# A change to a kernel

A Trainium2 kernel in Tile. Each change is traced through the code before it is run; then its result is given, and at the end why.

## The inputs

From the reference program:

~~~python
D_MODEL = 2048
BATCH = 1
SEQ = 512
DEPTH = 1
DEC_BATCH = 8
DEC_SEQ = 1
PAST_LEN = 2048
PAGE_SIZE = 128
N_META = 16
HG_WIDTH = D_MODEL // 2
AT_WIDTH = D_MODEL - HG_WIDTH
HG_DK = 128
HG_DV = 128
HG_HEADS = HG_WIDTH // HG_DV
HG_KW = HG_HEADS * HG_DK
AT_DQK = 64
AT_DV = 2 * AT_DQK
AT_HEADS = AT_WIDTH // AT_DV
AT_QKW = AT_HEADS * 2 * AT_DQK
N_BUCKETS = 32
MAX_DISTANCE = 128
MAX_EXACT = N_BUCKETS // 2
CHUNK = 64
Q_BLOCK = 128
RMS_EPS = 1e-6
NEG_INF = -1e30
PROJ_WIDTHS = [HG_KW, HG_KW, HG_WIDTH, HG_WIDTH, AT_QKW, AT_QKW, AT_WIDTH, AT_WIDTH]
D_IN = sum(PROJ_WIDTHS)
SPLIT_OFFSETS = [int(v) for v in np.cumsum(PROJ_WIDTHS)[:-1]]
kernel_name = "hymba_hgrn2_diffattn_decode_step"
_drawn_inputs = setup_inputs
def setup_inputs(seed: int = 0) -> dict:
    key = jax.random.key(seed)
    ks = jax.random.split(key, 16)
    n_pages = PAST_LEN // PAGE_SIZE
    n_phys = (5 * DEC_BATCH * n_pages + 3) // 4
    perm = jax.random.permutation(ks[5], n_phys)[:DEC_BATCH * n_pages]
    page_table = perm.reshape(DEC_BATCH, n_pages).astype(jnp.int32)
    f32 = jnp.float32
    return {
        "x_prompt": jax.random.normal(ks[0], (BATCH, SEQ, D_MODEL), f32),
        "x_sample": jax.random.normal(ks[1], (DEC_BATCH, DEC_SEQ, D_MODEL), f32),
        "cache_k": jax.random.normal(ks[2], (DEPTH, n_phys, PAGE_SIZE, AT_HEADS, 2 * AT_DQK), f32),
        "cache_v": jax.random.normal(ks[3], (DEPTH, n_phys, PAGE_SIZE, AT_HEADS, AT_DV), f32),
        "state_hgrn": 0.3 * jax.random.normal(ks[4], (DEPTH, DEC_BATCH, HG_HEADS, HG_DK, HG_DV), f32),
        "page_table": page_table,
        "meta_tokens": jax.random.normal(ks[6], (N_META, D_MODEL), f32),
        "rel_bias": 0.1 * jax.random.normal(ks[7], (N_BUCKETS, AT_HEADS), f32),
        "hgrn_lb": 0.1 * jax.random.normal(ks[8], (DEPTH + 1, HG_KW), f32),
        "norm_g": 1.0 + 0.02 * jax.random.normal(ks[9], (DEPTH, D_MODEL), f32),
        "w_in": jax.random.normal(ks[10], (DEPTH, D_MODEL, D_IN), f32) * D_MODEL ** -0.5,
        "hgrn_norm_g": 1.0 + 0.02 * jax.random.normal(ks[11], (DEPTH, HG_DV), f32),
        "diff_norm_g": 1.0 + 0.02 * jax.random.normal(ks[12], (DEPTH, AT_DV), f32),
        "diff_lambda": 0.1 * jax.random.normal(ks[13], (DEPTH, 4, AT_DQK), f32),
        "w_out": jax.random.normal(ks[14], (DEPTH, D_MODEL, D_MODEL), f32) * D_MODEL ** -0.5,
        "final_norm_g": 1.0 + 0.02 * jax.random.normal(ks[15], (D_MODEL,), f32),
    }
def setup_inputs(seed=0):
    import zlib
    import numpy as np
    out = dict(_drawn_inputs(seed))
    spreads = {}
    factors = {'rel_bias': 2.863,
     'hgrn_norm_g': 6.319,
     'diff_norm_g': 8.0,
     'diff_lambda': 8.0,
     'final_norm_g': 2.722}
    for name, (base, spread) in spreads.items():
        noise = np.random.default_rng([zlib.crc32(name.encode()), seed]).standard_normal(out[name].shape)
        drawn = base * np.exp(spread * noise) if base else spread * noise
        out[name] = __import__('jax').numpy.asarray(drawn.astype(out[name].dtype))
    for name, factor in factors.items():
        out[name] = (out[name] * factor).astype(out[name].dtype)
    return out
~~~

## The kernel

This version passes the check below. Parts that the changes do not touch are left out, as marked.

~~~python
import math
from contextlib import ExitStack
import numpy as np
import concourse.bass as bass
import concourse.tile as tile
from concourse import mybir
from concourse._compat import with_exitstack
F32 = mybir.dt.float32
F32R = mybir.dt.float32r
U32 = mybir.dt.uint32
I32 = mybir.dt.int32
AF = mybir.ActivationFunctionType
ALU = mybir.AluOpType
AX = mybir.AxisListType
P = 128
D = 2048
KC = D // P
# ... lines 18 to 27 stand in the diff
CHUNK = 64
EPS = 1e-6
NEG = -1e30
LAM_INIT = 0.8 - 0.6 * math.exp(-0.3 * 0)
W = 656
def rel_bucket(n):
    n = np.maximum(n, 0)
    nl = np.maximum(n, 16).astype(np.float32)
    large = 16 + (np.log(nl / np.float32(16)) / np.float32(math.log(128 / 16)) * np.float32(16)).astype(np.int32)
    return np.where(n < 16, n, np.minimum(large, 31))
def shape_constants():
# ... lines 39 to 49 stand in the diff
    far = np.full(P, rel_bucket(np.array(129)))
    near = rel_bucket(P - np.arange(P))
    new = np.zeros(P, np.int64)
# ... lines 53 to 60 stand in the diff
    def __init__(self, eng, clock, name):
        self.eng, self.clock, self.name = eng, clock, name
    def __getattr__(self, op):
        f = getattr(self.eng, op)
        def call(*a, **k):
            r = f(*a, **k)
            ap = a[0] if a else k["out"]
            if op == "tensor_reduce":
                ap = a[1]
            n = ap.free_size()
            if self.name == "pe":
# ... lines 72 to 77 stand in the diff
            return r
        return call
# ... lines 80 to 82 left out
def layer_kernel(ctx: ExitStack, tc: tile.TileContext, A):
    nc = tc.nc
    PSUM = bass.MemoryType.PSUM
    cp = ctx.enter_context(tc.tile_pool(name="const", bufs=1))
    big = ctx.enter_context(tc.tile_pool(name="big", bufs=1))
    wp = ctx.enter_context(tc.tile_pool(name="wp", bufs=2))
    mp = ctx.enter_context(tc.tile_pool(name="mp", bufs=1))
    sm = ctx.enter_context(tc.tile_pool(name="sm", bufs=2))
    psd = ctx.enter_context(tc.tile_pool(name="psd", bufs=3, space=PSUM))
    pst = ctx.enter_context(tc.tile_pool(name="pst", bufs=2, space=PSUM))
# ... lines 93 to 101 stand in the diff
        return pst.tile([P, 512], F32, name=name, tag="tp")
    def sc(name):
# ... lines 104 to 140 stand in the diff
    LEAD = 3
    def win(o):
# ... lines 143 to 149 stand in the diff
        blocks.append((f"ak{h}", win(AK + h), hk_))
    for h in range(H):
        blocks.append((f"av{h}", win(AV + h), hk_))
# ... lines 153 to 164 left out
    NB = len(blocks)
    raws, parts, psums = {}, {}, {}
    def load_raw(i):
        b, z = divmod(i, 2)
        if b < NB:
            raws[i] = wp.tile([P, KC // 2, P], F32, name="raw", tag="raw", bufs=3)
            load(out=raws[i], in_=blocks[b][1][z * D // 2:(z + 1) * D // 2, :].rearrange("(k p) n -> p k n", p=P))
    def split(u):
        if u >= NB * NG:
            return
        b, g = divmod(u, NG)
        i, z = divmod(u, NG // 2)
        raw = raws[i][:, z * GK:(z + 1) * GK, :]
        hi = wp.tile([P, GK, P], F32R, name="hi", tag="hi", bufs=4)
        lo = wp.tile([P, GK, P], F32R, name="lo", tag="lo", bufs=4)
        S.copy(hi, raw)
        (V if lo_on_dve(b, g) else G).tensor_tensor(lo, raw, hi.bitcast(F32), op=ALU.subtract)
        parts[u] = (hi, lo)
        if z == NG // 2 - 1:
# ... lines 184 to 239 stand in the diff
    lb = cp.tile([P, H], F32, name="lb")
    lb1 = cp.tile([P, H], F32, name="lb1")
    bm = cp.tile([P, 3, H], F32, name="bm")
    bdec = cp.tile([P, NPG, 2 * H], F32, name="bdec")
# ... lines 244 to 250 stand in the diff
        S.activation(dsum, dsum, AF.Exp)
        V.tensor_tensor(nlam, dsum[:, 1:2], dsum[:, 0:1], op=ALU.subtract)
# ... lines 253 to 259 stand in the diff
        V.tensor_tensor(lbm, lbe[:, 0, :], lbe[:, 1, :], op=ALU.add)
        V.reciprocal(lbm, lbm)
        V.tensor_tensor(lb, lbe[:, 0, :], lbm, op=ALU.mult)
        V.tensor_scalar(lb1, lb, -1.0, 1.0, op0=ALU.mult, op1=ALU.add)
        brow = hw.tile([H, W], F32, name="brow", tag="brow")
        for c0, c1 in ((0, 512), (512, W)):
# ... lines 266 to 268 left out
        load(out=rowd, in_=brow)
# ... lines 270 to 272 left out
        for i in range(3):
            T.matmul(t[:, i * H:(i + 1) * H], oh[:, OF + i * P:OF + (i + 1) * P], relb, start=True, stop=True)
        V.tensor_copy(bm.rearrange("p m h -> p (m h)"), t[:, :3 * H])
        for c in range(2):
# ... lines 277 to 282 stand in the diff
    mid = ctx.enter_context(ExitStack())
    hw = mid.enter_context(tc.tile_pool(name="hw", bufs=1))
    aq = mp.tile([P, H, CQ], F32, name="aq")
    ak = [None] * H
    hgm = [None] * H
    akS = cp.tile([P, NS, H], F32, name="akS")
    avS = cp.tile([P, NS, H], F32, name="avS")
# ... lines 290 to 298 left out
    slot = [0]
    flags = {}
# ... lines 301 to 303 left out
        flags[name] = slot[0]
    def spawn(gen, *after):
        threads.append([gen, list(after), 0])
# ... lines 307 to 318 left out
        return ran
    def fill():
# ... lines 321 to 338 stand in the diff
        while len(loaded) < min(upto, len(steps)):
            kind, s, g = steps[len(loaded)]
# ... lines 341 to 343 left out
            i = s * NPG + g
            t = pg.tile([P, H * P], F32, name="pgt", tag="pg", bufs=NPB)
# ... lines 346 to 365 stand in the diff
                spawn(softmax_dec(s), "snew")
        else:
# ... lines 368 to 379 stand in the diff
        load_pages(i + 1 + AHEAD)
        return True
# ... lines 382 to 384 left out
        V.tensor_tensor(scp, scp, bdec, op=ALU.add)
# ... lines 386 to 394 left out
        t2 = tp("t_mb")
# ... lines 396 to 402 left out
        t3 = tp("t_sum")
# ... lines 404 to 407 left out
        c1 = cf.rearrange("p (h c) -> p h c", c=2)[:, :, 1]
        V.tensor_scalar(c1, c1, nlam, None, op0=ALU.mult)
# ... lines 410 to 414 left out
        ws[s] = w
# ... lines 416 to 423 left out
    def decode_q():
        for b in range(2):
            qs = hw.tile([NS, 512], F32, name="qs", tag="t3", bufs=2)
# ... lines 427 to 433 stand in the diff
        yield
    def decode_snew():
# ... lines 436 to 446 left out
    def to_tok(src, h, name, tag, dst, dst_s):
        t = tp("t_" + name)
# ... lines 449 to 468 stand in the diff
            sq = hw.tile([P, 512], F32, name="sq", tag="t6")[:, :n]
        S.activation(sq, o, AF.Square)
# ... lines 471 to 474 left out
        S.activation(sq, sq, AF.Exp, scale=-0.5)
        yield
        fill()
        V.scalar_tensor_tensor(o, o, g, sq, op0=ALU.mult, op1=ALU.mult)
    avs = {}
    def attn_head(h):
        av = avs[h]
# ... lines 482 to 505 stand in the diff
    def attn():
        live = {}
        for n in range(4 * H + 3):
            h, j = divmod(n, 4)
            if n < 4 * H and j == 0:
                if f"head{h}" not in flags or flags[f"head{h}"] >= slot[0]:
                    yield f"head{h}"
                head = heads[h]
            i3, i2, i1 = live.get(n - 3), live.get(n - 2), live.get(n - 1)
# ... lines 515 to 523 stand in the diff
                    spawn(norm_chain(aq[:, a["h"], 0:SEQ], SEQ, gat, "ra"), f"attn{a['h']}")
                del live[n - 3]
            if i2:
                a, jj = i2["head"], i2["j"]
                L2 = (jj + 1) * P
                t = tp("t_w")
# ... lines 530 to 576 stand in the diff
        return hw.tile([P, CK], F32, name=n, tag=tag, bufs=bufs)
# ... lines 578 to 612 stand in the diff
        vkm = sm.tile([NM, 2, P], F32, name="vkm", bufs=1)
        S.copy(vkm.rearrange("p a d -> p (a d)"), t[:NM, P:3 * P])
        vtok = hw.tile([P, 4, P], F32, name="hvtok", tag="t5", bufs=2)
        S.copy(vtok.rearrange("p j d -> p (j d)"), vt)
        yield
        sd = pg.tile([P, NS, P], F32, name="sd", tag="pg", bufs=NPB)
        load(out=sd, in_=A["state_hgrn"][0, :, h].rearrange("s k v -> k s v"))
        vb = pg.tile([P, NS, P], F32, name="vb", tag="pg", bufs=NPB)
# ... lines 621 to 627 stand in the diff
        S.copy(ktok.rearrange("p j d -> p (j d)"), kt)
        st = sm.tile([P, P], F32, name="st", tag="st", bufs=5)
        S.copy(st, t[:, 0:P])
        yield f"hq{h}"
# ... lines 632 to 639 stand in the diff
                am, s0, s1, jj = prev
                op = psv.tile([P, 512], F32, name="ho", tag="pv")
                T.matmul(op[:, :P], vtok[:, jj, :], am, start=True, stop=False)
                q0 = jj * P
# ... lines 644 to 652 stand in the diff
            if prev:
                S.copy(o[:, jj * P:(jj + 1) * P], op[:, :P])
            prev = None
# ... lines 656 to 662 stand in the diff
                st = sm.tile([P, P], F32, name="st", tag="st", bufs=5)
                V.scalar_tensor_tensor(st, s1, eb[:, q0 + P - 1:q0 + P], u1[:, :P], op0=ALU.mult, op1=ALU.add)
                prev = (am, s0, s1, j)
            if j == 0:
# ... lines 667 to 676 stand in the diff
                S.copy(oSh[:, h, :], t[:, 0:NS])
            yield
        flag(f"hgrn{h}")
        yield from norm_chain(o[:, 0:SEQ], SEQ, ghg, "rh")
# ... lines 681 to 687 stand in the diff
        flag(name)
        if kind == "aq":
            evac(ps, aq[:, h, :], name)
            if h == H - 1:
                spawn(decode_q(), name)
# ... lines 693 to 699 stand in the diff
        elif kind == "av":
            avs[h] = hw.tile([P, CK], F32, name="av", tag="t0", bufs=1)
# ... lines 702 to 711 left out
        elif kind == "hi":
            hvs[h] = tl("hv", "t3", 2)
            evac(ps, hvs[h], name)
# ... lines 715 to 751 stand in the diff
        for o, g, gs, k0 in ((oSh.rearrange("p h s -> p (h s)"), ghg, gSh, 0), (oSa.rearrange("p s h -> p (s h)"), gat, gSa, H)):
            sq = sm.tile([P, NS * H], F32, name="sqs", bufs=1)
# ... lines 754 to 763 stand in the diff
    QW = D // NQ
# ... lines 765 to 809 left out
    def out_end(p):
# ... lines 811 to 833 left out
        else:
            V.tensor_scalar(xsm[0], xsm[0], r[:NS, 2:3], None, op0=ALU.mult)
            V.tensor_scalar(xsm[1][:, 0:QW], xsm[1][:, 0:QW], r[:NS, 2:3], None, op0=ALU.mult)
            V.scalar_tensor_tensor(xsm[1][:, QW:], xsm[1][:, QW:], r[:NS, 2:3], gl[:NS], op0=ALU.mult, op1=ALU.mult)
# ... lines 838 to 844 stand in the diff
            while any(f"hnorm{h}" not in flags for h in range(H)):
# ... lines 846 to 878 left out
    last = {}
    for ins in list(nc.cur_bb.bb.instructions):
        e = ins.engine
        if e in last:
            tc.add_manual_dep(ins, last[e].name, mybir.DependencyInfo(mybir.DependencyClass.NoSync, mybir.DependencyReason.DATA),
                              reason="order of issue")
        last[e] = ins
# ... lines 886 to 906 left out
~~~

## The check

Each version is built for the chip and then run in the instruction-level simulator with its race detector on. The run must end, and the outputs must be finite and agree with the reference within bounds. A version can fail by a data race, a semaphore race, a deadlock, NaN or inf, wrong values, a read of memory that it has not written, or a refusal by the build. The simulator fills memory that was never written with NaN and refuses most reads of bytes that still belong to an earlier tile. Tile gives a tile its slot at its first write; tiles of one tag take their slots in the order in which the code first writes them, while other ready work may be reordered; a deadlock over slots is found when the kernel is built.

## Change 1, to the kernel above

~~~diff
--- before.py
+++ after.py
@@ -18,10 +18,11 @@
 SEQ = 512
 NS = 8
 NM = 16
+CK = NM + SEQ + NS
+CQ = SEQ + NS
 S0 = SEQ
-M0 = SEQ + NS
-CQ = SEQ + NS
-CK = SEQ + NS + NM
+K0 = NM + SEQ
+NKEY = NM + SEQ
 H = 8
 NPG = 16
 NPHYS = 160
@@ -39,11 +40,11 @@
     ident = np.eye(P, dtype=np.float32)
     t = np.arange(P)
     pair = ((t[:, None] // CHUNK == t[None, :] // CHUNK) & (t[:, None] <= t[None, :])).astype(np.float32)
-    ones = np.ones((P, P), np.float32)
     scan = np.ones((P, CK), np.float32)
-    scan[:, 0:SEQ:CHUNK] = 0.0
-    scan[:, S0:M0 + 1] = 0.0
-    cst = np.concatenate([ident, pair, ones, scan], axis=1)
+    scan[:, 0] = 0.0
+    scan[:, NM:K0:CHUNK] = 0.0
+    scan[:, K0:] = 0.0
+    cst = np.concatenate([ident, pair, scan], axis=1)
     x = np.arange(W)
     dist = 400 - np.where(x < 528, x, x - W)
     strip = np.where(dist >= 0, rel_bucket(dist), 32)
@@ -53,8 +54,6 @@
     cols = np.concatenate([strip, far, near, new])
     oh = (np.arange(33)[:, None] == cols[None, :]).astype(np.float32)
     return cst, oh
-CI, CP_, CO, CS = 0, P, 2 * P, 3 * P
-NCST = 3 * P + CK
 OF = W
 NOH = W + 3 * P
 class Counted:
@@ -72,6 +71,8 @@
                 t = 0.11 if op == "transpose" else n * (1 if ap_dtype(a[1]) == F32R else 4) / 2400 + 0.004
             elif self.name == "dve":
                 t = 0.065 + n / 960 + (0.06 if op in ("scalar_tensor_tensor", "tensor_tensor_reduce") else 0)
+            elif self.name == "act":
+                t = 0.18 + n / 1400
             else:
                 t = 0.0
             self.clock[self.name] += t
@@ -93,9 +94,13 @@
     pss = ctx.enter_context(tc.tile_pool(name="pss", bufs=2, space=PSUM))
     psv = ctx.enter_context(tc.tile_pool(name="psv", bufs=1, space=PSUM))
     dr = ctx.enter_context(tc.tile_pool(name="dr", bufs=1, space=bass.MemoryType.DRAM))
-    clock = {"pe": 0.0, "dve": 0.0}
-    V, S, G, T = Counted(nc.vector, clock, "dve"), nc.scalar, nc.gpsimd, Counted(nc.tensor, clock, "pe")
+    clock = {"pe": 0.0, "dve": 0.0, "act": 0.0}
+    V, G, T = Counted(nc.vector, clock, "dve"), nc.gpsimd, Counted(nc.tensor, clock, "pe")
     load, store = nc.sync.dma_start, nc.scalar.dma_start
+    class Act(Counted):
+        def __getattr__(self, op):
+            return getattr(self.eng, op) if op == "preload_act_table_set" else Counted.__getattr__(self, op)
+    S = Act(nc.scalar, clock, "act")
     EXPLN = "natural_log_exp_and_others"
     S.preload_act_table_set(EXPLN)
     def tp(name):
@@ -104,37 +109,29 @@
         return pss.tile([P, 512], F32, name=name, tag="sc")
     pre = ctx.enter_context(ExitStack())
     hw = pre.enter_context(tc.tile_pool(name="pre", bufs=1))
-    cst = cp.tile([P, NCST], F32, name="cst")
-    x_src = [[(0, P, A["x_prompt"][0, j * P:(j + 1) * P, :])] for j in range(4)]
-    x_src.append([(0, NS, A["x_sample"][:, 0, :]), (NS, NM, A["meta_tokens"])])
-    xn = [P, P, P, P, NS + NM]
-    xs = []
-    for j in (4, 0, 1, 2, 3):
-        t = hw.tile([P, D], F32, name=f"x{j}", tag=f"L{j}")
-        xs.append(t)
-        for (r0, n, s_) in x_src[j]:
-            load(out=t[r0:r0 + n, :], in_=s_)
+    ident = cp.tile([P, P], F32, name="ident")
+    load(out=ident, in_=A["cst"][:, 0:P])
+    xn = [P, P, P, P, NM + NS]
+    xs = [None] * 5
+    def load_x(j):
+        xs[j] = hw.tile([P, D], F32, name=f"x{j}", tag=f"L{j % 4}")
         if j == 4:
-            load(out=cst, in_=A["cst"])
-    xs = xs[1:] + xs[:1]
-    ident = cst[:, CI:CI + P]
-    pairm = cst[:, CP_:CP_ + P].bitcast(U32)
-    ones = cst[:, CO:CO + P]
-    scanm = cst[:, CS:CS + CK]
-    rows = hw.tile([34, P], F32, name="rows", tag="rows")
-    store(out=rows[0:16, :], in_=A["norm_g"][0].rearrange("(k p) -> k p", p=P))
-    store(out=rows[16:32, :], in_=A["hgrn_lb"].rearrange("r (h p) -> (r h) p", p=P))
-    store(out=rows[32:33, :], in_=A["hgrn_norm_g"])
-    store(out=rows[33:34, :], in_=A["diff_norm_g"])
-    oh = hw.tile([33, NOH], F32, name="oh", tag="oh")
-    store(out=oh, in_=A["oh"])
-    relb = hw.tile([33, H], F32, name="relb", tag="relb")
-    V.memset(relb[32:33, :], NEG)
-    store(out=relb[0:32, :], in_=A["rel_bias"])
-    dl = hw.tile([P, 256], F32, name="dl", tag="dl")
-    store(out=dl, in_=A["diff_lambda"].rearrange("a b c -> a (b c)").to_broadcast([P, 256]))
-    ptab = cp.tile([1, P], I32, name="ptab")
-    store(out=ptab, in_=A["page_table"].rearrange("(o s) p -> o (s p)", o=1))
+            load(out=xs[j][0:NM, :], in_=A["meta_tokens"])
+            load(out=xs[j][NM:NM + NS, :], in_=A["x_sample"][:, 0, :])
+        else:
+            load(out=xs[j], in_=A["x_prompt"][0, j * P:(j + 1) * P, :])
+    gB = hw.tile([P, D], F32, name="gB", tag="gB")
+    store(out=gB, in_=A["norm_g"].to_broadcast([P, D]))
+    xs4 = hw.tile([NM + NS, D], F32, name="x4", tag="L3")
+    xs[4] = xs4
+    load(out=xs4[0:NM, :], in_=A["meta_tokens"])
+    load(out=xs4[NM:NM + NS, :], in_=A["x_sample"][:, 0, :])
+    load_x(0)
+    load_x(1)
+    ones = cp.tile([P, P], F32, name="ones")
+    G.memset(ones, 1.0)
+    eps = cp.tile([P, 1], F32, name="eps")
+    G.memset(eps, EPS)
     GK = 4
     NPB = 6
     NG = KC // GK
@@ -143,7 +140,8 @@
         return A["w_in"][0, :, o * P:(o + 1) * P]
     HQ, HF, HI, HG, AQ, AK, AV, AG = (8 * i for i in range(8))
     blocks = []
-    hq_, hk_ = ((0, CQ // 2), (CQ // 2, CQ)), ((0, CK // 2), (CK // 2, CK))
+    MID = NM + SEQ // 2
+    hq_, hk_ = ((NM, MID), (MID, CK)), ((0, MID), (MID, CK))
     for h in range(H):
         blocks.append((f"aq{h}", win(AQ + h), hq_))
     for h in range(H):
@@ -184,56 +182,93 @@
             load_raw(i + 3)
     def lo_on_dve(b, g):
         return b < 2 or (b < 8 and g % 2 == 0) or (b >= NIN + KC // 2 and g % 2 == 0)
-    def group(u, mh, ml):
+    def group(u, mh, ml, only=None):
         b, g = divmod(u, NG)
         halves = blocks[b][2]
-        if g == 0:
+        if b not in psums:
             psums[b] = [psd.tile([P, c1 - c0], F32, name="ps", tag="ps") for c0, c1 in halves]
-        hi, lo = parts.pop(u)
-        for (c0, c1), ps in zip(halves, psums[b]):
+        hi, lo = parts[u] if only == 0 else parts.pop(u)
+        for z, ((c0, c1), ps) in enumerate(zip(halves, psums[b])):
+            if only not in (None, z):
+                continue
             for kk in range(GK):
                 k = g * GK + kk
-                T.matmul(ps, hi[:, kk, :], mh[k][:, c0:c1], start=k == 0, stop=False)
-                T.matmul(ps, hi[:, kk, :], ml[k][:, c0:c1], start=False, stop=False)
+                T.matmul(ps, hi[:, kk, :], mh[g][:, kk, c0:c1], start=k == 0, stop=False)
+                T.matmul(ps, hi[:, kk, :], ml[g][:, kk, c0:c1], start=False, stop=False)
             for kk in range(GK):
                 k = g * GK + kk
-                T.matmul(ps, lo[:, kk, :], mh[k][:, c0:c1], start=False, stop=k == KC - 1)
-    for i in range(3):
-        load_raw(i)
-    t = tp("t_rows")
-    T.transpose(t[:, :34], rows, ident[:34, :34])
-    cols = cp.tile([P, 34], F32, name="cols")
-    V.tensor_copy(cols, t[:, :34])
-    gx = cols[:, 0:16]
-    ghg, gat = cols[:, 32:33], cp.tile([P, 1], F32, name="gat")
-    V.tensor_scalar(gat, cols[:, 33:34], 1.0 - LAM_INIT, None, op0=ALU.mult)
-    eps = cp.tile([P, 1], F32, name="eps")
-    V.memset(eps, EPS)
-    junk = hw.tile([P, D], mybir.dt.bfloat16, name="junk", tag="junk")
-    xh = [big.tile([P, CK], F32R, name=f"xh{k}", tag=f"xh{k}") for k in range(KC)]
-    xl = [big.tile([P, CK], F32R, name=f"xl{k}", tag=f"xl{k}") for k in range(KC)]
-    for j in (4, 0, 1, 2, 3):
+                T.matmul(ps, lo[:, kk, :], mh[g][:, kk, c0:c1], start=False, stop=k == KC - 1)
+    load_raw(0)
+    xh = [big.tile([P, GK, CK], F32R, name=f"xh{g}", tag=f"xh{g}") for g in range(NG)]
+    xl = [big.tile([P, GK, CK], F32R, name=f"xl{g}", tag=f"xl{g}") for g in range(NG)]
+    junk = mp.tile([P, D], mybir.dt.bfloat16, name="junk", tag="aq")
+    turn = [0]
+    def normalise(j):
         n = xn[j]
         ss = sm.tile([P, 1], F32, name="ss", bufs=4)
         S.activation(junk[:n], xs[j][:n], AF.Square, accum_out=ss[:n])
         S.activation(ss[:n], ss[:n], AF.Ln, scale=1.0 / D, bias=eps[:n])
         S.activation(ss[:n], ss[:n], AF.Exp, scale=-0.5)
-        V.tensor_scalar(xs[j][:n], xs[j][:n], ss[:n], None, op0=ALU.mult)
+        for c0 in range(0, D, 512):
+            c1 = c0 + 512
+            V.scalar_tensor_tensor(xs[j][:n, c0:c1], xs[j][:n, c0:c1], ss[:n], gB[:n, c0:c1], op0=ALU.mult, op1=ALU.mult)
+    def to_columns(j, g):
+        turn[0] += 1
+        t = (tp if turn[0] % 2 else sc)("t_x")
+        for kk in range(GK):
+            T.transpose(t[:, kk * P:(kk + 1) * P], xs[j][:, (g * GK + kk) * P:(g * GK + kk + 1) * P], ident)
+        t3 = t.rearrange("p (k c) -> p k c", c=P)
+        cs = slice(NM + j * P, NM + (j + 1) * P)
+        S.copy(xh[g][:, :, cs], t3)
+        V.tensor_tensor(xl[g][:, :, cs], t3, xh[g][:, :, cs].bitcast(F32), op=ALU.subtract)
+    normalise(4)
     t = sc("t_xs")
     for k in range(KC):
-        T.transpose(t[:, k * 24:k * 24 + 24], xs[4][:24, k * P:(k + 1) * P], ident[:24, :24])
-    for u in range(LEAD):
+        T.transpose(t[:, k * 24:k * 24 + 24], xs4[:, k * P:(k + 1) * P], ident[:24, :24])
+    x24 = hw.tile([P, KC, 24], F32, name="x24", tag="x24")
+    V.tensor_copy(x24.rearrange("p k c -> p (k c)"), t[:, :KC * 24])
+    load_x(2)
+    load_x(3)
+    load_raw(1)
+    load_raw(2)
+    for u in range(2):
         split(u)
-    for k in range(KC):
-        ks = slice(k * P, (k + 1) * P)
-        t4 = tp("t_x")
-        for j in range(4):
-            T.transpose(t4[:, j * P:(j + 1) * P], xs[j][:, ks], ident)
-        S.activation(xh[k][:, :SEQ], t4, AF.Copy, scale=gx[:, k:k + 1])
-        V.scalar_tensor_tensor(xl[k][:, :SEQ], t4, gx[:, k:k + 1], xh[k][:, :SEQ].bitcast(F32), op0=ALU.mult, op1=ALU.subtract)
-        tk = t[:, k * 24:k * 24 + 24]
-        S.activation(xh[k][:, SEQ:CK], tk, AF.Copy, scale=gx[:, k:k + 1])
-        V.scalar_tensor_tensor(xl[k][:, SEQ:CK], tk, gx[:, k:k + 1], xh[k][:, SEQ:CK].bitcast(F32), op0=ALU.mult, op1=ALU.subtract)
+    for g in range(NG):
+        for c0, c1, s0, s1 in ((0, NM, 0, NM), (K0, CK, NM, NM + NS)):
+            xv = x24[:, g * GK:(g + 1) * GK, s0:s1]
+            G.tensor_copy(xh[g][:, :, c0:c1], xv)
+            G.tensor_tensor(xl[g][:, :, c0:c1], xv, xh[g][:, :, c0:c1].bitcast(F32), op=ALU.subtract)
+    normalise(0)
+    normalise(1)
+    for j in range(2):
+        for g in range(NG):
+            to_columns(j, g)
+    normalise(2)
+    split(2)
+    normalise(3)
+    split(3)
+    for g in range(NG):
+        group(g, xh, xl, 0)
+        to_columns(2, g)
+    for g in range(NG):
+        to_columns(3, g)
+    rows = hw.tile([18, P], F32, name="rows", tag="rows")
+    store(out=rows[0:16, :], in_=A["hgrn_lb"].rearrange("r (h p) -> (r h) p", p=P))
+    store(out=rows[16:17, :], in_=A["hgrn_norm_g"])
+    store(out=rows[17:18, :], in_=A["diff_norm_g"])
+    oh = hw.tile([33, NOH], F32, name="oh", tag="oh")
+    store(out=oh, in_=A["oh"])
+    relb = hw.tile([33, H], F32, name="relb", tag="relb")
+    V.memset(relb[32:33, :], NEG)
+    store(out=relb[0:32, :], in_=A["rel_bias"])
+    dl = hw.tile([P, 256], F32, name="dl", tag="dl")
+    store(out=dl, in_=A["diff_lambda"].rearrange("a b c -> a (b c)").to_broadcast([P, 256]))
+    ptab = cp.tile([1, P], I32, name="ptab")
+    store(out=ptab, in_=A["page_table"].rearrange("(o s) p -> o (s p)", o=1))
+    cst = cp.tile([P, P + CK], F32, name="cst")
+    store(out=cst, in_=A["cst"][:, P:])
+    pairm = cst[:, 0:P].bitcast(U32)
+    scanm = cst[:, P:P + CK]
     dp = hw.tile([P, 2, 64], F32, name="dp", tag="dp")
     dlv = dl.rearrange("p (a b c) -> p a b c", a=2, b=2)
     nlam = cp.tile([P, 1], F32, name="nlam")
@@ -244,7 +279,14 @@
     b_far, b_near, b_new = bm[:, 0, :], bm[:, 1, :], bm[:, 2, :]
     rowd = dr.tile([H, W], F32, name="rowd")
     skew = dr.tile([H, P * W], F32, name="skew")
+    gat = cp.tile([P, 1], F32, name="gat")
+    cols = cp.tile([P, 18], F32, name="cols")
+    ghg = cols[:, 16:17]
     def small_constants():
+        t = tp("t_rows")
+        T.transpose(t[:, :18], rows, ident[:18, :18])
+        V.tensor_copy(cols, t[:, :18])
+        V.tensor_scalar(gat, cols[:, 17:18], 1.0 - LAM_INIT, None, op0=ALU.mult)
         V.tensor_tensor(dp, dlv[:, :, 0, :], dlv[:, :, 1, :], op=ALU.mult)
         dsum = sm.tile([P, 2], F32, name="dsum", bufs=1)
         V.tensor_reduce(dsum, dp, axis=AX.X, op=ALU.add)
@@ -253,7 +295,7 @@
         V.tensor_scalar(nlam, nlam, -LAM_INIT, None, op0=ALU.add)
         lbm = sm.tile([P, H], F32, name="lbm", bufs=1)
         lbe = sm.tile([P, 2, H], F32, name="lbe", bufs=1)
-        lbr = cols[:, 16:32].rearrange("p (r h) -> p r h", r=2)
+        lbr = cols[:, 0:16].rearrange("p (r h) -> p r h", r=2)
         V.tensor_tensor(lbm, lbr[:, 0, :], lbr[:, 1, :], op=ALU.max)
         V.tensor_tensor(lbe, lbr, lbm.unsqueeze(1).to_broadcast([P, 2, H]), op=ALU.subtract)
         S.activation(lbe, lbe, AF.Exp)
@@ -277,6 +319,9 @@
             bv = bdec.rearrange("p g (h c) -> p g h c", c=2)[:, :, :, c]
             V.tensor_copy(bv[:, 0:NPG - 1, :], b_far.unsqueeze(1).to_broadcast([P, NPG - 1, H]))
             V.tensor_copy(bv[:, NPG - 1, :], b_near)
+    for g in range(NG):
+        group(g, xh, xl, 1)
+        split(NG + g)
     small_constants()
     pre.close()
     pg = ctx.enter_context(tc.tile_pool(name="pg", bufs=1))
@@ -321,18 +366,26 @@
         while clock["dve"] < clock["pe"] and page_step():
             pass
         clock["dve"] = max(clock["dve"], clock["pe"])
+        clock["act"] = max(clock["act"], clock["pe"] - 2.0)
+    def later(slots, **k):
+        def gen():
+            yield slots
+            store(**k)
+        spawn(gen())
     qd = dr.tile([NS, H * P], F32, name="qd")
     hvd = [dr.tile([NS, P], F32, name=f"hvd{h}") for h in range(H)]
     ck = A["cache_k"][0].rearrange("g t h d -> g t (h d)")
     cv = A["cache_v"][0].rearrange("g t h d -> g t (h d)")
     scs, qbs, ws, accs = {}, {}, {}, {}
     AHEAD = NPB - 1
-    plan = [("k", 0), ("k", 1)]
+    ACT_SLACK = 0.0
+    steps = [("k", s, g) for s in range(2) for g in range(NPG)]
     for s in range(NS):
-        plan.append(("v", s))
-        if s + 2 < NS:
-            plan.append(("k", s + 2))
-    steps = [(kind, s, g) for kind, s in plan for g in range(NPG)]
+        ks = [("k", s + 2, g) for g in range(NPG)] if s + 2 < NS else []
+        vs = [("v", s, g) for g in range(NPG)]
+        steps += ks[:2]
+        for i in range(NPG):
+            steps += vs[i:i + 1] + ks[i + 2:i + 3]
     loaded = []
     done = [0]
     def load_pages(upto):
@@ -346,20 +399,33 @@
             r = nc.sync.value_load(ptab[0:1, i:i + 1], min_val=0, max_val=NPHYS - 1)
             load(out=t, in_=(ck if kind == "k" else cv)[bass.ds(r, 1), :, :].rearrange("o t c -> (o t) c"))
             loaded.append(t)
+    scaled = set()
+    def scale_page(i):
+        kind, s, g = steps[i]
+        vt = loaded[i].rearrange("p (h d) -> p h d", d=P)
+        for h in range(H):
+            S.activation(vt[:, h, :], vt[:, h, :], AF.Copy, scale=ws[s][:, g, h:h + 1])
+        scaled.add(i)
+    def prepare(i):
+        while i < len(steps) and steps[i][0] == "k":
+            i += 1
+        if i < len(loaded) and i not in scaled and f"w{steps[i][1]}" in flags and clock["act"] < clock["pe"] + ACT_SLACK:
+            scale_page(i)
     def page_step():
         i = done[0]
         if i >= len(steps):
             return False
         kind, s, g = steps[i]
-        if kind == "k" and flags.get("q", slot[0]) >= slot[0]:
+        if kind == "k" and (flags.get("q", slot[0]) >= slot[0] or g == 0 and s > 1 and f"w{s - 2}" not in flags):
             return False
-        if kind == "v" and f"w{s}" not in flags:
+        if kind == "v" and (f"w{s}" not in flags or g == 0 and s and flags.get(f"pv{s - 1}", slot[0]) >= slot[0]):
             return False
         load_pages(i + 1)
         pt = loaded[i]
         if kind == "k":
             if g == 0:
                 scs[s] = sm.tile([P, NPG + 1, 2 * H], F32, name="scd", bufs=2)
+            prepare(i + 1)
             V.tensor_tensor(pt, pt, qbs[s], op=ALU.mult)
             V.tensor_reduce(scs[s][:, g, :], pt.rearrange("p (a d) -> p a d", d=64), axis=AX.X, op=ALU.add)
             if g == NPG - 1:
@@ -368,12 +434,18 @@
             if g == 0:
                 accs[s] = pg.tile([P, H, P], F32, name="acc", tag="acc")
             acc, w = accs[s], ws[s]
+            prepare(i + 1)
             vt = pt.rearrange("p (h d) -> p h d", d=P)
-            for h in range(H):
-                if g == 0:
-                    V.tensor_scalar(acc[:, h, :], vt[:, h, :], w[:, g, h:h + 1], None, op0=ALU.mult)
-                else:
-                    V.scalar_tensor_tensor(acc[:, h, :], vt[:, h, :], w[:, g, h:h + 1], acc[:, h, :], op0=ALU.mult, op1=ALU.add)
+            if g and i in scaled:
+                V.tensor_tensor(acc, acc, vt, op=ALU.add)
+            elif i in scaled:
+                V.tensor_copy(acc, vt)
+            else:
+                for h in range(H):
+                    if g == 0:
+                        V.tensor_scalar(acc[:, h, :], vt[:, h, :], w[:, g, h:h + 1], None, op0=ALU.mult)
+                    else:
+                        V.scalar_tensor_tensor(acc[:, h, :], vt[:, h, :], w[:, g, h:h + 1], acc[:, h, :], op0=ALU.mult, op1=ALU.add)
             if g == NPG - 1:
                 spawn(pv_end(s))
         done[0] += 1
@@ -427,7 +499,7 @@
             t = tp("t_q")
             for h in range(4):
                 T.transpose(t[:NS, h * P:(h + 1) * P], aq[:, b * 4 + h, S0:S0 + NS], ident)
-            V.tensor_scalar(qs, t[:NS, :], -1.0, None, op0=ALU.mult)
+            S.activation(qs, t[:NS, :], AF.Copy, scale=-1.0)
             store(out=qd[:, b * 512:(b + 1) * 512], in_=qs)
         load_pages(AHEAD)
         flag("q")
@@ -449,20 +521,16 @@
         for j in range(4):
             T.transpose(t[:, j * P:(j + 1) * P], src[:, j * P:(j + 1) * P], ident)
         t2 = tp("t2_" + name)
-        T.transpose(t2[:NS + NM, 0:P], src[:, S0:CK], ident)
-        T.transpose(t2[:NM, P:2 * P], src[:, M0:CK], ident)
-        tok = hw.tile([P, 4, P], F32, name=name, tag=tag, bufs=2)
-        S.copy(tok.rearrange("p j d -> p (j d)"), t)
-        st = sm.tile([NS + NM, P], F32, name="stk", bufs=1)
-        S.copy(st, t2[:NS + NM, 0:P])
-        vm = sm.tile([NM, P], F32, name="vm", bufs=2)
-        S.copy(vm, t2[:NM, P:2 * P])
-        store(out=dst[0, 0, NM:, h, :].rearrange("(j p) d -> p j d", p=P), in_=tok)
-        store(out=dst[0, 0, 0:NM, h, :], in_=st[NS:NS + NM])
-        store(out=dst_s[0, :, 0, h, :], in_=st[0:NS])
-        return tok, vm
+        T.transpose(t2[:NM + NS, 0:P], src[:, SEQ:CK], ident)
+        tok = hw.tile([P, 5, P], F32, name=name, tag=tag, bufs=2)
+        S.copy(tok[:, 0:4, :].rearrange("p j d -> p (j d)"), t)
+        S.copy(tok[:NM + NS, 4, :], t2[:NM + NS, 0:P])
+        store(out=dst[0, 0, 0:SEQ, h, :].rearrange("(j p) d -> p j d", p=P), in_=tok[:, 0:4, :])
+        store(out=dst[0, 0, SEQ:NKEY, h, :], in_=tok[0:NM, 4, :])
+        store(out=dst_s[0, :, 0, h, :], in_=tok[NM:NM + NS, 4, :])
+        return tok
     def k_out(h):
-        to_tok(ak[h], h, "ktok", "t4", A["k_prompt"], A["k_sample"])
+        to_tok(ak[h], h, "ktok", "t5", A["k_prompt"], A["k_sample"])
         yield
     def norm_chain(o, n, g, name, sq=None):
         if sq is None:
@@ -482,24 +550,10 @@
         strip = hw.tile([P, 528], F32, name="strip", tag="t1", bufs=2)
         flat = skew[h]
         load(out=strip, in_=bass.AP(tensor=flat.tensor, offset=flat.offset, ap=[[W - 1, P], [1, 528]]))
-        vtok, vm = to_tok(av, h, "vtok", "t5", A["v_prompt"], A["v_sample"])
-        V.tensor_copy(avS[:, :, h], av[:, S0:S0 + NS])
-        yield
-        pms = []
-        for c in range(2):
-            cs = slice(c * 64, (c + 1) * 64)
-            pm = sc("pm")
-            for i in range(4):
-                T.matmul(pm[:, (3 - i) * NM:(4 - i) * NM], aq[cs, h, i * P:(i + 1) * P], ak[h][cs, M0:CK], start=True, stop=True)
-            pms.append(pm)
-        smt = sm.tile([P, 2, 4, NM], F32, name="smt")
-        for c in range(2):
-            V.tensor_tensor(smt[:, c], pms[c][:, :4 * NM].rearrange("p (j m) -> p j m", j=4),
-                            strip[:, 0:512].rearrange("p (j x) -> p j x", x=P)[:, :, 0:NM], op=ALU.add)
-        mm = sm.tile([P, 2, 4], F32, name="mm")
-        V.tensor_reduce(mm, smt, axis=AX.X, op=ALU.min)
-        heads[h] = dict(h=h, strip=strip, vtok=vtok, vm=vm, smt=smt, mm=mm, nm=sm.tile([P, 2, 4], F32, name="nm"),
-                        s1=sm.tile([P, 2, 4], F32, name="s1"), s2=sm.tile([P, 2, 4], F32, name="s2"))
+        vtok = to_tok(av, h, "vtok", "t5", A["v_prompt"], A["v_sample"])
+        G.tensor_copy(avS[:, :, h], av[:, K0:CK])
+        heads[h] = dict(h=h, strip=strip, vtok=vtok, nm=sm.tile([P, 3, 4], F32, name="nm"),
+                        s1=sm.tile([P, 4, 2], F32, name="s1"))
         flag(f"head{h}")
         yield
     heads = {}
@@ -515,9 +569,9 @@
             if i3:
                 a, jj = i3["head"], i3["j"]
                 o = i3["o"]
-                T.matmul(o[:, :P], a["vm"], i3["wmT"], start=True, stop=False)
                 for i in range(jj + 1):
-                    T.matmul(o[:, :P], a["vtok"][:, i, :], i3["wT"][:, i * P:(i + 1) * P], start=False, stop=i == jj)
+                    T.matmul(o[:, :P], a["vtok"][:, i, :], i3["wT"][:, i * P:(i + 1) * P], start=i == 0, stop=False)
+                T.matmul(o[:, :P], a["vtok"][0:NM, jj + 1, :], i3["wmT"], start=False, stop=True)
                 S.copy(aq[:, a["h"], jj * P:(jj + 1) * P], o[:, :P])
                 if jj == 3:
                     flag(f"attn{a['h']}")
@@ -530,47 +584,51 @@
                 for i in range(jj + 1):
                     T.transpose(t[:, i * P:(i + 1) * P], i2["p"][0][:, i * P:(i + 1) * P], ident)
                 i2["o"] = psv.tile([P, 512], F32, name="o", tag="pv")
-                T.transpose(i2["o"][:NM, P:2 * P], i2["wm"], ident)
+                T.transpose(i2["o"][:NM, P:2 * P], i2["p"][0][:, L2:L2 + NM], ident)
                 i2["wT"] = hw.tile([P, 512], F32, name="wT", tag="t4", bufs=2)
                 S.copy(i2["wT"][:, :L2], t[:, :L2])
                 i2["wmT"] = sm.tile([NM, P], F32, name="wmT")
                 S.copy(i2["wmT"], i2["o"][:NM, P:2 * P])
             if n < 4 * H:
-                L = (j + 1) * P
-                it = dict(head=head, j=j, p=[], sc=[])
+                L = (j + 1) * P + NM
+                it = dict(head=head, j=j, p=[], sc=[], se=[])
                 live[n] = it
                 for c in range(2):
                     cs = slice(c * 64, (c + 1) * 64)
                     s_ = sc("sc")
-                    T.matmul(s_[:, :L], aq[cs, h, j * P:(j + 1) * P], ak[h][cs, 0:L], start=True, stop=True)
+                    T.matmul(s_[:, :min(L, 512)], aq[cs, h, j * P:(j + 1) * P], ak[h][cs, 0:min(L, 512)], start=True, stop=True)
                     it["sc"].append(s_)
+                    if L > 512:
+                        e_ = tp("se")
+                        T.matmul(e_[:, :NM], aq[cs, h, j * P:(j + 1) * P], ak[h][cs, 512:L], start=True, stop=True)
+                        it["se"].append(e_)
+            if i1:
+                a, jj = i1["head"], i1["j"]
+                L1 = (jj + 1) * P + NM
+                p0, p1 = i1["p"]
+                r = sm.tile([P, 2], F32, name="r")
+                V.reciprocal(r, a["s1"][:, jj, :])
+                V.tensor_scalar(r[:, 1:2], r[:, 1:2], nlam, None, op0=ALU.mult)
+                S.activation(p1[:, :L1], p1[:, :L1], AF.Copy, scale=r[:, 1:2])
             fill()
             if i1:
-                a, jj = i1["head"], i1["j"]
-                L1 = (jj + 1) * P
-                r = sm.tile([P, 2], F32, name="r")
-                V.tensor_tensor(r, a["s1"][:, :, jj], a["s2"][:, :, jj], op=ALU.add)
-                V.reciprocal(r, r)
-                V.tensor_scalar(r[:, 1:2], r[:, 1:2], nlam, None, op0=ALU.mult)
-                p0, p1 = i1["p"]
-                V.tensor_scalar(p1[:, :L1], p1[:, :L1], r[:, 1:2], None, op0=ALU.mult)
                 V.scalar_tensor_tensor(p0[:, :L1], p0[:, :L1], r[:, 0:1], p1[:, :L1], op0=ALU.mult, op1=ALU.add)
-                pm_ = a["smt"][:, :, 3 - jj, :]
-                wm = i1["wm"] = sm.tile([P, NM], F32, name="wm")
-                V.tensor_scalar(wm, pm_[:, 1, :], r[:, 1:2], None, op0=ALU.mult)
-                V.scalar_tensor_tensor(wm, pm_[:, 0, :], r[:, 0:1], wm, op0=ALU.mult, op1=ALU.add)
             if n < 4 * H:
                 a = head
+                x0 = 384 - j * P
                 for c in range(2):
-                    p = hw.tile([P, 512], F32, name=f"p{c}", tag=f"t{2 + c}", bufs=2)
+                    p = hw.tile([P, NKEY], F32, name=f"p{c}", tag=f"t{2 + c}", bufs=2)
                     it["p"].append(p)
-                    V.tensor_tensor_reduce(p[:, :L], it["sc"][c][:, :L], a["strip"][:, 400 - j * P:528], 1.0, a["mm"][:, c, 3 - j:4 - j],
+                    m = 3.0e38
+                    if L > 512:
+                        m = a["nm"][:, 2, c:c + 1]
+                        V.tensor_tensor_reduce(p[:, 512:L], it["se"][c][:, :NM], a["strip"][:, x0 + 512:x0 + L], 1.0, 3.0e38,
+                                               op0=ALU.add, op1=ALU.min, accum_out=m)
+                    V.tensor_tensor_reduce(p[:, :min(L, 512)], it["sc"][c][:, :min(L, 512)], a["strip"][:, x0:x0 + min(L, 512)], 1.0, m,
                                            op0=ALU.add, op1=ALU.min, accum_out=a["nm"][:, c, j:j + 1])
                 for c in range(2):
                     p, nm = it["p"][c], a["nm"][:, c, j:j + 1]
-                    S.activation(p[:, :L], p[:, :L], AF.Exp, bias=nm, scale=-1.0, accum_out=a["s1"][:, c, j:j + 1])
-                    pm_ = a["smt"][:, c, 3 - j, :]
-                    S.activation(pm_, pm_, AF.Exp, bias=nm, scale=-1.0, accum_out=a["s2"][:, c, j:j + 1])
+                    S.activation(p[:, :L], p[:, :L], AF.Exp, bias=nm, scale=-1.0, accum_out=a["s1"][:, j, c:c + 1])
             yield
     fts, hvs, qes, ebs = {}, {}, {}, {}
     def tl(n, tag, bufs):
@@ -578,35 +636,33 @@
     def hgrn(h):
         f = fts[h]
         kx, b = tl("hk", "t1", 2), tl("hb", "t1", 2)
-        V.tensor_scalar(f, f, lb1[:, h:h + 1], lb[:, h:h + 1], op0=ALU.mult, op1=ALU.add)
-        V.tensor_scalar(kx, f, -1.0, 1.0, op0=ALU.mult, op1=ALU.add)
+        S.activation(f, f, AF.Identity, scale=lb1[:, h:h + 1], bias=lb[:, h:h + 1])
+        S.activation(kx, f, AF.Identity, scale=-1.0, bias=1.0)
         S.activation(f, f, AF.Ln)
         yield f"hgrn{h - 1}" if h else None
         V.tensor_tensor_scan(b, scanm, f, 0.0, op0=ALU.mult, op1=ALU.add)
         ke, kd, eb = f, tl("kd", "t2", 2), tl("eb", "t2", 2)
         ebs[h] = eb
         S.activation(eb, b, AF.Exp)
-        S.activation(ke, b, AF.Exp, scale=-1.0)
-        bl = b[:, CHUNK - 1:SEQ:CHUNK]
-        V.tensor_tensor(kd[:, :SEQ].rearrange("p (c t) -> p c t", t=CHUNK), bl.unsqueeze(2).to_broadcast([P, 8, CHUNK]),
-                        b[:, :SEQ].rearrange("p (c t) -> p c t", t=CHUNK), op=ALU.subtract)
-        V.tensor_tensor(kd[:, M0:CK], b[:, CK - 1:CK].to_broadcast([P, NM]), b[:, M0:CK], op=ALU.subtract)
-        yield
-        S.activation(kd[:, :SEQ], kd[:, :SEQ], AF.Exp)
-        S.activation(kd[:, M0:CK], kd[:, M0:CK], AF.Exp)
-        V.tensor_tensor(ke[:, :SEQ], ke[:, :SEQ], kx[:, :SEQ], op=ALU.mult)
-        yield
-        V.tensor_tensor(kd[:, :SEQ], kd[:, :SEQ], kx[:, :SEQ], op=ALU.mult)
-        V.tensor_tensor(kd[:, M0:CK], kd[:, M0:CK], kx[:, M0:CK], op=ALU.mult)
+        S.activation(ke[:, 0:K0], b[:, 0:K0], AF.Exp, scale=-1.0)
+        bl = b[:, NM + CHUNK - 1:K0:CHUNK]
+        G.tensor_tensor(kd[:, NM:K0].rearrange("p (c t) -> p c t", t=CHUNK), bl.unsqueeze(2).to_broadcast([P, 8, CHUNK]),
+                        b[:, NM:K0].rearrange("p (c t) -> p c t", t=CHUNK), op=ALU.subtract)
+        G.tensor_tensor(kd[:, 0:NM], b[:, NM - 1:NM].to_broadcast([P, NM]), b[:, 0:NM], op=ALU.subtract)
+        yield
+        S.activation(kd[:, 0:K0], kd[:, 0:K0], AF.Exp)
+        G.tensor_tensor(ke[:, NM:K0], ke[:, NM:K0], kx[:, NM:K0], op=ALU.mult)
+        yield
+        G.tensor_tensor(kd[:, 0:K0], kd[:, 0:K0], kx[:, 0:K0], op=ALU.mult)
         yield f"hi{h}"
         v = hvs[h]
         t = sc("t_hv")
-        T.transpose(t[:NS, 0:P], v[:, S0:S0 + NS], ident)
-        T.transpose(t[:NM, P:2 * P], v[:, M0:CK], ident)
-        T.transpose(t[:NM, 2 * P:3 * P], kd[:, M0:CK], ident)
+        T.transpose(t[:NS, 0:P], v[:, K0:CK], ident)
+        T.transpose(t[:NM, P:2 * P], v[:, 0:NM], ident)
+        T.transpose(t[:NM, 2 * P:3 * P], kd[:, 0:NM], ident)
         vt = tp("t_hvt")
         for j in range(4):
-            T.transpose(vt[:, j * P:(j + 1) * P], v[:, j * P:(j + 1) * P], ident)
+            T.transpose(vt[:, j * P:(j + 1) * P], v[:, NM + j * P:NM + (j + 1) * P], ident)
         hv8 = sm.tile([NS, P], F32, name="hv8", bufs=1)
         S.copy(hv8, t[:NS, 0:P])
         store(out=hvd[h], in_=hv8)
@@ -621,7 +677,7 @@
         load(out=vb, in_=hvd[h].rearrange("(o s) d -> o s d", o=1).to_broadcast([P, NS, P]))
         kt = tp("t_hkt")
         for j in range(4):
-            T.transpose(kt[:, j * P:(j + 1) * P], kd[:, j * P:(j + 1) * P], ident)
+            T.transpose(kt[:, j * P:(j + 1) * P], kd[:, NM + j * P:NM + (j + 1) * P], ident)
         t = sc("t_s0")
         T.matmul(t[:, 0:P], vkm[:, 1, :], vkm[:, 0, :], start=True, stop=True)
         ktok = hw.tile([P, 4, P], F32, name="hktok", tag="t4", bufs=2)
@@ -632,8 +688,8 @@
         qe = qes[h]
         o = mp.tile([P, CQ], F32, name="hgm", tag=f"ak{h}")
         hgm[h] = o
-        eS = eb[:, S0:S0 + NS].unsqueeze(2).to_broadcast([P, NS, P])
-        kS = kx[:, S0:S0 + NS].unsqueeze(2).to_broadcast([P, NS, P])
+        eS = eb[:, K0:CK].unsqueeze(2).to_broadcast([P, NS, P])
+        kS = kx[:, K0:CK].unsqueeze(2).to_broadcast([P, NS, P])
         prev = None
         for j in range(5):
             if prev:
@@ -644,9 +700,9 @@
                 T.matmul(op[:, 0:CHUNK], s0, qe[:, q0:q0 + CHUNK], start=False, stop=False)
                 T.matmul(op[:, CHUNK:P], s1, qe[:, q0 + CHUNK:q0 + P], start=False, stop=True)
             if j < 4:
-                cs = slice(j * P, (j + 1) * P)
+                ks, cs = slice(NM + j * P, NM + (j + 1) * P), slice(j * P, (j + 1) * P)
                 ap, u0, u1 = sc("at"), sc("up"), tp("up")
-                T.matmul(ap[:, :P], ke[:, cs], qe[:, cs], start=True, stop=True)
+                T.matmul(ap[:, :P], ke[:, ks], qe[:, cs], start=True, stop=True)
                 T.matmul(u0[:, :P], ktok[0:CHUNK, j, :], vtok[0:CHUNK, j, :], start=True, stop=True)
                 T.matmul(u1[:, :P], ktok[CHUNK:P, j, :], vtok[CHUNK:P, j, :], start=True, stop=True)
             fill()
@@ -656,7 +712,7 @@
             if j < 4:
                 am = amask[j % 2]
                 V.copy_predicated(am, pairm, ap[:, :P])
-                q0 = j * P
+                q0 = NM + j * P
                 s0 = st
                 s1 = sm.tile([P, P], F32, name="st", tag="st", bufs=5)
                 V.scalar_tensor_tensor(s1, s0, eb[:, q0 + CHUNK - 1:q0 + CHUNK], u0[:, :P], op0=ALU.mult, op1=ALU.add)
@@ -667,10 +723,10 @@
                 G.tensor_tensor(vb, vb, kS, op=ALU.mult)
                 G.tensor_tensor(sd, sd, eS, op=ALU.mult)
             if j == 2:
-                V.tensor_tensor(sd, sd, vb, op=ALU.add)
+                G.tensor_tensor(sd, sd, vb, op=ALU.add)
             if j == 4:
-                store(out=A["s_prompt"][0, 0, h], in_=st)
-                store(out=A["s_sample"][0, :, h].rearrange("s k v -> k s v"), in_=sd)
+                later(2, out=A["s_prompt"][0, 0, h], in_=st)
+                later(2, out=A["s_sample"][0, :, h].rearrange("s k v -> k s v"), in_=sd)
                 t = tp("t_os")
                 for s in range(NS):
                     T.matmul(t[:, s:s + 1], sd[:, s, :], qe[:, S0 + s:S0 + s + 1], start=True, stop=True)
@@ -681,7 +737,8 @@
         flag(f"hnorm{h}")
     def evac(ps, dst, name):
         for (c0, c1), p in zip(blocks[bidx[name]][2], ps):
-            S.activation(dst[:, c0:c1], p, AF.Copy, scale=-0.125 if name[:2] == "aq" else 1.0)
+            o_ = 0 if dst.free_size() == CK else NM
+            S.activation(dst[:, c0 - o_:c1 - o_], p, AF.Copy, scale=-0.125 if name[:2] == "aq" else 1.0)
     bidx = {b[0]: i for i, b in enumerate(blocks)}
     def block_done(name, ps):
         kind, h = name[:2], int(name[2:]) if name[0] != "o" else 0
@@ -693,7 +750,7 @@
         elif kind == "ak":
             ak[h] = mp.tile([P, CK], F32, name=f"ak{h}", tag=f"ak{h}")
             evac(ps, ak[h], name)
-            V.tensor_copy(akS[:, :, h], ak[h][:, S0:S0 + NS])
+            G.tensor_copy(akS[:, :, h], ak[h][:, K0:CK])
             spawn(k_out(h), name)
             if h == H - 1:
                 spawn(decode_snew(), name)
@@ -715,37 +772,39 @@
         elif kind == "hq":
             qe = qes[h] = hw.tile([P, CQ], F32, name="qe", tag="t3", bufs=2)
             eb = ebs[h]
-            half = CQ // 2
-            V.tensor_tensor(qe[:, 0:half], ps[0], eb[:, 0:half], op=ALU.mult)
-            V.tensor_tensor(qe[:, half:SEQ], ps[1][:, 0:SEQ - half], eb[:, half:SEQ], op=ALU.mult)
-            V.tensor_copy(qe[:, S0:CQ], ps[1][:, SEQ - half:half])
+            half = SEQ // 2
+            V.tensor_tensor(qe[:, 0:half], ps[0], eb[:, NM:MID], op=ALU.mult)
+            V.tensor_tensor(qe[:, half:SEQ], ps[1][:, 0:half], eb[:, MID:K0], op=ALU.mult)
+            V.tensor_copy(qe[:, S0:CQ], ps[1][:, half:half + NS])
         elif kind in ("hg", "ag"):
             g = hw.tile([P, CQ], F32, name="gate", tag="t3", bufs=2)
             for (c0, c1), p in zip(hq_, ps):
-                S.activation(g[:, c0:c1], p, AF.Silu)
+                S.activation(g[:, c0 - NM:c1 - NM], p, AF.Silu)
             mix, gs = (hgm[h], gSh) if kind == "hg" else (aq[:, h, :], gSa)
             if name == blocks[NIN - 1][0]:
-                for _ in gate(g, mix, gs[:, h, :]):
+                for _ in gate(g, mix, gs[:, h, :], True):
                     pass
                 flag("gates")
             else:
                 spawn(gate(g, mix, gs[:, h, :]), name)
         else:
             out_block(int(name[1]), int(name[2:]), ps[0])
-    def gate(g, mix, gs):
-        fill()
-        V.tensor_tensor(mix[:, 0:SEQ], mix[:, 0:SEQ], g[:, 0:SEQ], op=ALU.mult)
-        V.tensor_copy(gs, g[:, S0:CQ])
-        yield
-    mh, ml = [None] * KC, [None] * KC
+    def gate(g, mix, gs, last=False):
+        e = V if last else G
+        e.tensor_tensor(mix[:, 0:SEQ], mix[:, 0:SEQ], g[:, 0:SEQ], op=ALU.mult)
+        e.tensor_copy(gs, g[:, S0:CQ])
+        yield
+    mh, ml = [None] * NG, [None] * NG
     def mixed(k):
         return hgm[k] if k < H else aq[:, k - H, :]
     def mix_split(k, c0, c1):
-        if mh[k] is None:
-            mh[k] = big.tile([P, CQ], F32R, name=f"mh{k}", tag=f"xh{k}")
-            ml[k] = big.tile([P, CQ], F32R, name=f"ml{k}", tag=f"xl{k}")
-        S.copy(mh[k][:, c0:c1], mixed(k)[:, c0:c1])
-        V.tensor_tensor(ml[k][:, c0:c1], mixed(k)[:, c0:c1], mh[k][:, c0:c1].bitcast(F32), op=ALU.subtract)
+        g, kk = divmod(k, GK)
+        if mh[g] is None:
+            mh[g] = big.tile([P, GK, CQ], F32R, name=f"mh{g}", tag=f"xh{g}")
+            ml[g] = big.tile([P, GK, CQ], F32R, name=f"ml{g}", tag=f"xl{g}")
+        hi, lo = mh[g][:, kk, c0:c1], ml[g][:, kk, c0:c1]
+        S.copy(hi, mixed(k)[:, c0:c1])
+        V.tensor_tensor(lo, mixed(k)[:, c0:c1], hi.bitcast(F32), op=ALU.subtract)
     def decode_end():
         V.tensor_tensor(wnew, wnew, avS, op=ALU.mult)
         V.tensor_tensor(oSa, oSa, wnew, op=ALU.add)
@@ -754,10 +813,11 @@
             yield from norm_chain(o, NS * H, g, "rs", sq)
             ov = oSh if k0 == 0 else oSa.rearrange("p s h -> p h s")
             V.tensor_tensor(gs, gs, ov, op=ALU.mult)
-            for h in range(H):
-                k = k0 + h
-                V.tensor_copy(mh[k][:, S0:CQ], gs[:, h, :])
-                V.tensor_tensor(ml[k][:, S0:CQ], gs[:, h, :], mh[k][:, S0:CQ].bitcast(F32), op=ALU.subtract)
+            for g in range(2):
+                gg = k0 // GK + g
+                gv = gs[:, g * GK:(g + 1) * GK, :]
+                V.tensor_copy(mh[gg][:, :, S0:CQ], gv)
+                V.tensor_tensor(ml[gg][:, :, S0:CQ], gv, mh[gg][:, :, S0:CQ].bitcast(F32), op=ALU.subtract)
             yield
         flag("samp")
     NQ = 4
@@ -838,7 +898,8 @@
             for i in range(2):
                 store(out=A["y_sample"][:, 0, i * 1024:(i + 1) * 1024], in_=xsm[i])
     todo = []
-    for u in range(NB * NG):
+    block_done(blocks[0][0], psums.pop(0))
+    for u in range(NG, NB * NG):
         slot[0] += 1
         b, g = divmod(u, NG)
         if b == NIN and g == 0:
~~~

### Trace

1. Hunks in order.
- Constants: CK=536, CQ=520, K0=NKEY=528. The key layout becomes meta 0:16, prompt 16:528, samples 528:536. `scan` and the `cst` columns change.
- Act wrapper and clock.
- Start: `ident`, `ones`, `eps`, `gB`, tags L0..L3.
- `xh`/`xl` become four tiles [P,4,536]; `group` gains `only`; `junk` moves to mp tag `aq`.
- `rows`, `oh`, `cst` load late; `small_constants` moves behind the second half of block 0.
- Page steps interleave K and V; Act may scale V pages; `later` delays two stores.
- `to_tok`, attention and HGRN take the new layout, with several operations moved to G or S.
- `mh`/`ml` regroup, `decode_end` is batched, and the main loop starts at NG.

2. Scan and constants. The host array is ident 128, pair 128, scan 536. The tile [P,664] takes `A["cst"][:, P:]`, which is 792-128=664. Resets stand at column 0, at 16,80,...,464, and at 528 onward. `bl` takes 79,143,...,527, which is eight values against eight chunks. Consistent.

3. Start buffers. `xs4` and x3 share tag L3 with one slot. x4's last readers are the sixteen `t_xs` transposes, emitted before `load_x(3)`, and of loaded data they need only `ident`, `gB` on the Act queue, and x4. None sits behind x3 on the sync queue. The x4 rows 0:16 and 16:24 are both loaded, and only 24 rows are read. `t_xs` uses 384 of 512 columns.

4. First half of block 0. `hq_` is (16,272),(272,536).
- Half 0 reads columns 16:272. `to_columns(0,g)` writes 16:144 and `to_columns(1,g)` writes 144:272, all before `group(g, xh, xl, 0)`.
- Half 1 needs 272:400, 400:528 and 528:536: the j=2 and j=3 transposes and the G copies from `x24`. All precede `group(g, xh, xl, 1)`.
- `parts[u]` is kept in the first pass and popped in the second. Splits 0..3 fill the four hi/lo slots; `split(4)` follows the pop of 0, whose readers are already written. It closes.

5. PSUM. Pools psd 3, pst 2, pss 2, psv 1 make eight banks. The two `ps` tiles are separate banks, so each half's `start=k == 0` clears only its own bank. The Trainium skill's PSUM page says that clear covers the whole 2 KiB bank of the quadrants written, and no other group is open there. GpSimd cannot touch PSUM: `x24` is first evacuated by V, and the G operands `av`, `ak[h]`, `b`, `kd`, `ke`, `kx`, `sd`, `g`, `mix` are SBUF tiles.

6. Does the main loop split a unit twice? `split(NG + g)` covers 4..7 and the loop starts at u=4. `LEAD = 3` is unchanged, but the loop's own split line is left out. If it is `split(u + LEAD)`, unit 7 is split again from the same `raws[3]`. The first pair then has no reader, and a second `load_raw(6)` writes the same data. Values stay right, and the unread pair frees a slot once written. The first `raw` 6 would wait for the second reading of raw 3, holding later sync loads such as `rowd`; nothing printed on Act between there and u=4 reads those. The unseen line leaves a residue.

7. Space. The start pool falls from five 8 KiB x slots plus a 4 KiB `junk` to four plus an 8 KiB `gB`. xh/xl bytes are equal: 16×2144 = 4×8576. Tag t5 grows 1 KiB over two slots; `smt`, `vm`, `stk` and `wm` leave. No pressure.

8. Attention, j=3: L=528, x0=0. The main tile takes keys 0:512 with strip 0:512; `se` takes keys 512:528 with strip 512:528. For j=0, x0=384 and L=144 end at 528. The old indices were token 400-128j+k and meta 384-128j+m, which equal x0+key in the new order. The extra minimum reaches the main reduction through `m = a["nm"][:, 2, c:c + 1]`, written just before on V. The Trainium skill's VectorE page warns that a same-engine scalar read needs a semaphore; Tile tracks that RAW dependence and generates its wait.

9. Weights times values. `vtok[:, i, :]` for i=0..jj is full, then `vtok[0:NM, jj + 1, :]`. At jj=3 that is slot 4, whose rows 0:24 come from `tok[:NM + NS, 4, :]`; rows 24:128 are unwritten and unread. The tail is transposed from `p0[:, L2:L2 + NM]`, inside L1. For `se`, two tp tiles follow `t_w`, whose copy to `wT` is already on Act; both are read by V after `fill()`, which needs no tp tile. No slot cycle.

10. HGRN. `kd` is produced on 0:528; `ke` takes its Exp on 0:528 and its product with `kx` on 16:528. Sample columns of `kd` are not read, and those of `ke` hold the old f and are not read. `qe` pairs ps[0] (256 wide) with eb 16:272 and ps[1][0:256] with eb 272:528, and takes samples from ps[1][256:264]. `q0 = jj*P` serves `qe`, and `q0 = NM + j*P` is set anew before `eb`. `evac` subtracts 16 when the destination is 520 wide. Correct.

11. Delayed stores. `later(2, ...)` binds `st` and `sd` at the call. Does the held `sd` block pages? After step i the code holds pages i+1..i+5; with `sd` that is six pg tiles for NPB=6. While `vb` is also held, the pages nearest consumption come first, and `prepare` looks at most to i+3 across a K pair. Slots sd, vb, i..i+3 make six, so an Act scale does not wait on a page that needs the delayed store. For `st`, the held tile plus the next head's s0, s1 and st make four of five. Whether the scheduler accepts an integer yield is in left-out lines; the third thread field, `0`, has the form of a wake slot.

12. Interleaved steps. For s=0 the order is k2.0, k2.1, v0.0, k2.2, ..., v0.13, k2.15, v0.14, v0.15. `scs` has two slots; k2.0 waits for `w0`, so scs[0] has been consumed unless `w` aliases it. `acc` has one slot, and v(s).0 waits for `pv{s-1}`, a flag whose setting is left out.

13. Is `ws` short of slots? softmax_dec(2) is spawned at k2.15 while v0.14 and v0.15 still read ws[0], and ws[1] is live. That is a third `w`. With two slots, a V write of the new `w` ordered before v0.14 would wait on a later instruction of its own queue. The tile line for `w` is left out. The thread crosses `t_mb` and `t_sum` before `ws[s] = w`, and two pages may go out in that time. Open, not shown.

14. Scaled pages. `scale_page` writes the page in place on Act from `ws[s]`, only once `w{s}` is flagged; V later adds or copies the same tile. `scaled` stops a second scaling and selects the unweighted add. Page g=0 takes `V.tensor_copy(acc, vt)`. Correct once each.

15. `decode_end` reuses the name `g` in its inner loop, after `norm_chain` has consumed the gain, and the outer loop rebinds it. `gg` runs 0,1 then 2,3, matching heads 0..7 and 8..15. `mh[g]` takes tag xh{g}, whose four k were read together by one group anyway.

16. Weighing. No printed line gives wrong columns, unwritten reads or an illegal operand. The riskiest new access is `ws` and the page tiles under interleaving; the guards on `w{s-2}` and `pv{s-1}` close `scs` and `acc`, and steps 6 and 13 leave a slot deadlock as the main residue. A pass is forecast.

Verdict before the run: it passes the check (chance of passing: 66 in 100).

### Result

The version passed the check.

## Why change 1 passed

A near version deadlocked:

~~~text
DeadlockException: Deadlock detected!
Tile scd_2752 (needed by I-2754, InstTensorReduce from kernel.py::65) is waiting for a slot of tag 'scd' (without tag= or offset=, a tile's tag is its name) of pool 'sm' (bufs=2); all of that tag's slots are held by scd_1520, scd_2136.
Tile pgt_2798 (needed by I-2808, InstDMACopy from kernel.py::400) is waiting for a slot of tag 'pg' of pool 'pg' (bufs=6); all of that tag's slots are held by pgt_2584, pgt_2597, pgt_2642, pgt_2700, pgt_2741, pgt_2755.
If the tiles on a line above must be live at the same time, raise bufs= for their tag or give some of them another tag.
  line 964, in kernel: with tile.TileContext(nc) as tc:
~~~

From that version to this one (the hunks that bear on the fault; 3 others are left out):

~~~diff
--- before.py
+++ after.py
@@ -417,5 +417,5 @@
             return False
         kind, s, g = steps[i]
-        if kind == "k" and flags.get("q", slot[0]) >= slot[0]:
+        if kind == "k" and (flags.get("q", slot[0]) >= slot[0] or g == 0 and s > 1 and f"w{s - 2}" not in flags):
             return False
         if kind == "v" and (f"w{s}" not in flags or g == 0 and s and flags.get(f"pv{s - 1}", slot[0]) >= slot[0]):
~~~

The place most easily broken is the interleaved page order. `steps += ks[:2]` puts the first two K pages of sequence s+2 ahead of the V pages of s, so a third score tile `scd` (tag with `bufs=2`) is wanted while the tiles of s and s+1 may still be held. The passing guard keeps K page 0 back: `g == 0 and s > 1 and f"w{s - 2}" not in flags`. The line that sets the flag `w{s-2}` is left out; as `ws[s]` is read only behind that flag, it is inferred that the softmax of s-2 has been issued by then, so that the readers of that older score tile come before the new tile's first write in the order of issue.

Without that clause the near version deadlocked: `scd_2752`, needed by I-2754, an `InstTensorReduce`, waits while `scd_1520` and `scd_2136` hold both slots. `pgt_2798` then waits behind six held `pg` pages. That the kernel's manual edges, `reason="order of issue"`, put the releasing softmax instructions behind the blocked reduce on the same engine is likely; the message does not name the releaser. Three other hunks between the two versions are not printed, so what they change is not shown here. The deciding rule, two slots taken in order of first write, comes from the code, the message and what the check says of Tile. Nothing reached a chip.

The trace in hindsight. Step 12 decided it: `scs` has two slots and "k2.0 waits for `w0`". The near version's message concerns exactly that tag.

Step 8 holds: "the old indices were token 400-128j+k and meta 384-128j+m, which equal x0+key in the new order". The token indices agree, since x0+16+k = 400-128j+k. The removed code keeps meta for block j at slot 3-j, whose strip start is 384-128j, so that agrees too.

Step 11 is false where it says that `prepare` looks at most to i+3. At the end of the first K run, k1.14 is step 30, and `prepare(31)` skips three K pages to v0.0 at index 34, which is i+4 and already among the 35 entries of `loaded`; if `w0` is flagged by then, that page can be scaled there. The slots sd, vb and i..i+4 would be seven, so the count of six does not cover this case; the pass shows only that no deadlock followed.

Steps 6, 11, 12 and 13 rest partly on left-out lines: the loop's split, the integer yield, where `pv` is flagged, and the slots of `w`. The pass settles their deadlock doubts for this build and the simulator only; how those lines read stays unseen.

To carry over. When a change interleaves two streams of work, compare each tag's `bufs` with the tiles the new order keeps live, and find the guard that puts the old tile's last reader before the new tile's first write.
